# A change to a kernel

A Trainium2 kernel in Tile. Each change is traced through the code before it is run; then its result is given, and at the end why.

## The inputs

From the reference program:

~~~python
D_MODEL = 1024
BATCH = 1
SEQ = 256
DEPTH = 2
HEAD_DIM = 64
N_RET_HEADS = 6
N_ATTN_HEADS = 6
N_GMLP_GROUPS = 4
GMLP_GROUP_DIM = 64
RET_WIDTH = N_RET_HEADS * HEAD_DIM
ATTN_WIDTH = N_ATTN_HEADS * HEAD_DIM
GMLP_WIDTH = N_GMLP_GROUPS * GMLP_GROUP_DIM
MIX_WIDTH = RET_WIDTH + ATTN_WIDTH + GMLP_WIDTH
IN_PROJ_WIDTH = 4 * RET_WIDTH + 3 * ATTN_WIDTH + 2 * GMLP_WIDTH
RET_CHUNK = 128
GMLP_CHUNK = 128
DILATED_PATTERNS = ((128, 1), (512, 4), (2048, 16))
ROPE_THETA = 10000.0
FFN_HIDDEN = ((8 * D_MODEL + 3 * 256 - 1) // (3 * 256)) * 256
EPS = 1e-6
DEPTH_2 = 1
GRID_W = 64
CTX_LEN = 256
SSD_EXPAND = 2
D_INNER = SSD_EXPAND * D_MODEL
SSD_HEADDIM = 64
SSD_HEADS = D_INNER // SSD_HEADDIM
SSD_GROUPS = 4
SSD_STATE = 128
SSD_CONV = 5
SSD_CHUNK = 128
D_BC = SSD_GROUPS * SSD_STATE
D_XBC = D_INNER + 2 * D_BC
POOL_WINDOWS = (2, 4, 8, 16)
POOL_WIDTH = D_MODEL
POOL_GROUPS = len(POOL_WINDOWS)
POOL_GROUP_DIM = POOL_WIDTH // POOL_GROUPS
MOE_GROUPS = 4
def setup_inputs(seed=0):
    out = dict(first_inputs(seed))
    for name, value in second_inputs(seed + 1).items():
        if name != "x":
            out[name + "_2"] = value
    return out
def setup_inputs(seed=0):
    import zlib
    import numpy as np
    out = dict(_drawn_inputs(seed))
    spreads = {}
    factors = {'ctx_2': 8.0,
     'c_ctx_2': 8.0,
     'b_gate_2': 6.802,
     'conv_b_2': 57.187,
     'd_skip_2': 64.0,
     'ssd_norm_g_2': 5.235,
     'ln2_b_2': 2.971,
     'b_router_group_2': 20.561,
     'b_router_expert_2': 8.0}
    for name, (base, spread) in spreads.items():
        noise = np.random.default_rng([zlib.crc32(name.encode()), seed]).standard_normal(out[name].shape)
        drawn = base * np.exp(spread * noise) if base else spread * noise
        out[name] = __import__('jax').numpy.asarray(drawn.astype(out[name].dtype))
    for name, factor in factors.items():
        out[name] = (out[name] * factor).astype(out[name].dtype)
    return out
~~~

## The kernel

This version passes the check below. Parts that the changes do not touch are left out, as marked.

~~~python
import math
from contextlib import ExitStack
import numpy as np
import concourse.bass as bass
import concourse.tile as tile
from concourse import mybir
F32 = mybir.dt.float32
F32R = mybir.dt.float32r
I32 = mybir.dt.int32
AF = mybir.ActivationFunctionType
OP = mybir.AluOpType
AX = mybir.AxisListType
PSUM = bass.MemoryType.PSUM
P = 128
S = 256
D = 1024
DEPTH = 2
NH = 6
HD = 64
FFN = 2816
NJ = FFN // P
EPS1 = 1e-6
EPS2 = 1e-5
ALPHA = 2.0 ** 0.25
NE = 32
CAP = 64
RING = 5
NSPL = 4
NA4 = 18
NA2 = 5
# ... lines 31 to 37 stand in the diff
YS = (1.5, 2.0, 1.5, 1.0, 1.5, 1.5, 1.5, 1.5, 1.5, 1.5)
VBB_AT = (2, 3, 5, 7)
# ... lines 40 to 45 stand in the diff
V_GFFN = 16
V_BS = 32
V_CW = 40
V_CB = 160
V_BG = 184
V_PS = 200
V_NG = 208
V_C = 224
V_LG = 240
V_LB = 248
V_N = 256
C_UF = 0
C_UB = 128
C_SF = 256
C_SB = 384
C_INV = 512
C_ID = 544
C_IO64 = 672
C_IO8 = 736
C_N = 744
R_DTB = 0
R_ALOG = 64
R_DSK = 128
R_BR = 160
R_N = 196
def consts():
    p = np.arange(P)
    c = np.zeros((P, C_N), np.float32)
    c[:, C_ID:C_ID + P] = np.eye(P)
    c[:, C_UF:C_UF + P] = p[:, None] <= p[None, :]
    c[:, C_UB:C_UB + P] = p[:, None] >= p[None, :]
    c[:, C_SF:C_SF + P] = p[:, None] > p[None, :]
    c[:, C_SB:C_SB + P] = p[:, None] < p[None, :]
    t = np.arange(S)[:, None]
    s = np.arange(S)[None, :]
# ... lines 81 to 166 left out
Z_ORDER = ("aq", "ak", "gg", "av", "rq", "rk", "rv", "rg")
# ... lines 168 to 170 left out
        self.gen, self.due, self.after, self.done = gen, 0.0, None, False
class Pair:
    def __init__(self, hi, lo):
        self.hi, self.lo = hi, lo
    def h(self, k):
        return self.hi[k // 4][:, k % 4, :]
    def l(self, k):
        return self.lo[k // 4][:, k % 4, :]
    def two(self, k):
        a = k % 4
        return self.hi[k // 4][:, a:a + 2, :], self.lo[k // 4][:, a:a + 2, :]
class Emit:
    def __init__(self, ctx, tc, A, out):
# ... lines 184 to 201 left out
        self.hip = ec(tc.tile_pool(name="hip", bufs=NSPL))
        self.lop = ec(tc.tile_pool(name="lop", bufs=NSPL))
# ... lines 204 to 226 left out
    def spawn(self, gen):
        t = Task(gen)
        self.tasks.append(t)
        self.step(t)
        return t
# ... lines 232 to 250 left out
    def join(self, t):
        while not t.done:
            due = [x for x in self.tasks if x.after is None or x.after.done]
            x = min(due, key=lambda x: x.due)
            self.clk = max(self.clk, x.due)
            self.step(x)
# ... lines 257 to 262 left out
    def tr(self, out, src, ident=None):
# ... lines 264 to 270 left out
    def start_plan(self, plan):
        self.plan = plan
        self.start_experts()
        self.il = self.live = self.isp = self.half_i = self.nsp = 0
        self.iu = 0
        self.ready_halves, self.pending_lo = [], []
        self.loaded = {}
        self.pump_loads()
    def pump_loads(self):
        while self.il < len(self.plan) and self.live < RING:
            kind, key, src, n = self.plan[self.il]
            raw = self.rawp.tile([P, 2048], F32, tag="raw", name=f"raw_{self.il}")
            self.nc.sync.dma_start(raw[:, :n], src)
            self.loaded[self.il] = raw
            self.il += 1
            self.live += 1
        while self.il == len(self.plan) and self.live < RING and RING_A <= self.rr < RING_A + RING:
            self.prefetch()
            self.live += 1
    def pump(self):
        self.pump_loads()
        while self.pending_lo:
            lo, src, hi, eng = self.pending_lo.pop(0)
            eng.tensor_tensor(lo, src, hi.bitcast(F32), op=OP.subtract)
        while self.nsp < NSPL:
            while self.isp < len(self.plan) and self.plan[self.isp][0] == "raw":
                self.isp += 1
            if self.isp >= len(self.plan) or self.isp not in self.loaded:
                break
            kind, key, src, n = self.plan[self.isp]
            raw = self.loaded[self.isp]
            h = n // 2
            self.n += 1
            hi = self.hip.tile([P, 1024], F32R, tag="hi", name=f"hi_{self.n}")[:, :h]
            lo = self.lop.tile([P, 1024], F32R, tag="lo", name=f"lo_{self.n}")[:, :h]
            s = raw[:, self.half_i * h:(self.half_i + 1) * h]
            if key[0] == "vo":
                sv = s.rearrange("p (k n) -> p k n", n=512)
# ... lines 309 to 315 stand in the diff
            if self.half_i == 2:
                self.half_i = 0
                del self.loaded[self.isp]
                self.isp += 1
                self.live -= 1
                self.pump_loads()
    def half(self, key, i):
        self.pump()
        if any(p[2] is self.ready_halves[0][2] for p in self.pending_lo):
            self.pump()
        k, j, hi, lo = self.ready_halves.pop(0)
        assert (k, j) == (key, i), (k, j, key, i)
        return hi, lo
    def done(self, n=1):
        self.nsp -= n
    def raw(self, key):
        while self.plan[self.iu][1] != key:
            assert self.plan[self.iu][0] != "raw", (self.plan[self.iu][1], key)
            self.iu += 1
        if self.iu not in self.loaded:
            self.pump_loads()
        t = self.loaded.pop(self.iu)
        self.iu += 1
        return t
    def raw_done(self):
        self.live -= 1
        self.pump_loads()
    def ps(self, pool):
        self.n += 1
        return pool.tile([P, 512], F32, tag=pool.name, name=f"{pool.name}{self.n}_{self.ph}")
    def pA(self):
        return self.ps(self.pa)
    def pB(self):
        return self.ps(self.pb)
    def pT(self):
        return self.ps(self.pt)
    def a4(self, name, dt=F32):
        self.n += 1
        return self.ar.tile([P, 1024], dt, tag="a4", name=f"{name}_{self.n}")
    def b4(self, name):
        self.n += 1
        return self.ar2.tile([P, 1024], F32, tag="b4", name=f"{name}_{self.n}")
    def m(self, n=512, dt=F32):
        self.n += 1
        return self.mp.tile([P, 512], dt, tag="m", name=f"m_{self.n}")[:, :n]
    def small(self, a, b=None):
        self.n += 1
        v = self.smp.tile([P, 16], F32, tag="sm", name=f"sm_{self.n}")[:, :a * (b or 1)]
        return v if b is None else v.rearrange("p (a b) -> p a b", b=b)
    def quarter(self, name, dt=F32R):
        return self.a4(name, dt).rearrange("p (k s) -> p k s", k=4)
    def pair(self, name):
        return Pair([self.quarter(name + "h"), self.quarter(name + "h")],
                    [self.quarter(name + "l"), self.quarter(name + "l")])
    def split(self, src, hi, lo):
        self.nc.scalar.activation(hi, src, AF.Copy)
        self.nc.vector.tensor_tensor(lo, src, hi.bitcast(F32), op=OP.subtract)
# ... lines 373 to 383 stand in the diff
        return [[self.x[t][:, n * 512:(n + 1) * 512] for n in range(2)] for t in range(2)]
    def natural(self, X, ps, key, n, kh, first, last):
        for i in range(2):
            hi, lo = self.half(key, i)
            for t in range(2):
                sl = slice(t * P, (t + 1) * P)
                for k in range(2):
                    kk = 4 * kh + 2 * i + k
                    c = slice(k * n, (k + 1) * n)
                    self.mm3(ps[t], X.h(kk)[:, sl], X.l(kk)[:, sl], hi[:, c], lo[:, c],
                             first and i == 0 and k == 0, last and i == 1 and k == 1)
            self.done()
    def natural_last(self, X, ps, key, n, kh):
        w = [self.half(key, i) for i in range(2)]
        for t in range(2):
            sl = slice(t * P, (t + 1) * P)
            for k in range(4):
                hi, lo = w[k // 2]
                c = slice((k % 2) * n, (k % 2 + 1) * n)
                self.mm3(ps[t], X.h(4 * kh + k)[:, sl], X.l(4 * kh + k)[:, sl], hi[:, c], lo[:, c], False, k == 3)
        self.done(2)
    def columns(self, ps, key, i, xs):
        hi, lo = self.half(key, i)
        n = len(xs)
        for k, (xh, xl) in enumerate(xs):
            c = slice(k * P, (k + 1) * P)
            self.mm3(ps, hi[:, c], lo[:, c], xh, xl, k == 0, k == n - 1)
        self.done()
    def transposes(self, src, k0):
        ps = self.pT()
        for k in range(2):
            for t in range(2):
                self.tr(ps[:, k * 256 + t * P:k * 256 + (t + 1) * P], src[t][:, (k0 + k) * P:(k0 + k + 1) * P])
        return ps.rearrange("p (k s) -> p k s", k=2)
    def scaled_split(self, ps, X, o, g):
# ... lines 419 to 423 left out
    def transpose_scaled(self, src, X, gcol, k0=0, k1=8, dst0=None):
# ... lines 425 to 429 left out
    def make_plan(self):
        A = self.A
        p = []
        def w(key, src, n=2048):
            p.append(("w", key, src, n))
        def r(key, src, n=2048):
            p.append(("raw", key, src, n))
        def ada(i):
            r(("ada", i), A["vada"][i // 8, i % 8])
        def fill(i):
            for f in FILLS[i]:
                w(("cx", f), A["vx"][f])
        def down(l, jj):
            w(("wdn", l, jj), A["wdn"][l, jj])
        for l in range(DEPTH):
            u = 0
            for nm in Z_ORDER:
                for kh in range(2):
                    if nm == "gg":
                        w(("z", l, nm, kh), A["wzb"][l, kh])
                    else:
                        w(("z", l, nm, kh), A["wza"][l, Z_INDEX[nm], kh], 1536)
# ... lines 452 to 470 left out
        for k, u in MIX_ORDER:
# ... lines 472 to 475 left out
            else:
                w(("vb" if u >= 8 else "vx", u), A["vx"][u])
# ... lines 478 to 492 left out
        return p
    def rope_tables(self):
        nc, per = self.nc, self.pr
        pf = self.small(2)
        nc.vector.tensor_copy(pf, self.pos)
        def t2():
            return self.m(64).rearrange("p (t i) -> p t i", t=2)
        ang, nf, w = t2(), t2(), t2()
        for t in range(2):
            nc.vector.tensor_scalar(ang[:, t, :], self.cst[:, C_INV:C_INV + 32], pf[:, t:t + 1], None, op0=OP.mult)
        ni = per.tile([P, 2, 32], I32, name="ni")
        nc.vector.tensor_scalar(nf, ang, 1.0 / (2.0 * math.pi), None, op0=OP.mult)
        nc.vector.tensor_copy(ni, nf)
        nc.vector.tensor_copy(nf, ni)
        c1 = 6.28125
        c2 = math.floor((2 * math.pi - c1) * 2 ** 21) / 2 ** 21
        c3 = 2 * math.pi - c1 - c2
        yield 0.5
        for c in (c1, c2, c3):
            nc.vector.scalar_tensor_tensor(ang, nf, -c, ang, op0=OP.mult, op1=OP.add)
        yield 0.5
        lim = 3.1415925
        self.cs = per.tile([P, 2, 2, 2, 32], F32, name="cos_sin")
        self.csr = per.tile([P, 2, 2, 2, 32], F32, name="cos_sin_r")
        for off, i in ((math.pi / 2, 0), (0.0, 1)):
            v = t2()
            nc.vector.tensor_scalar(v, ang, off, None, op0=OP.add)
            for s in (1.0, -1.0):
                nc.vector.tensor_scalar(w, v, s * math.pi, -s * 2.0 * math.pi,
                                        op0=OP.is_gt if s > 0 else OP.is_lt, op1=OP.mult)
                nc.vector.tensor_tensor(v, v, w, op=OP.add)
                yield 0.2
            nc.vector.tensor_scalar(v, v, -lim, lim, op0=OP.max, op1=OP.min)
            yield 0.5
            for j in range(2):
# ... lines 528 to 534 stand in the diff
            sl = slice(n * 512, (n + 1) * 512)
            for t in range(2):
                o = self.m()
                nc.vector.scalar_tensor_tensor(o, ps[t][n], s1[:, t:t + 1], g[:, sl], op0=OP.mult, op1=OP.mult)
                (nc.gpsimd, nc.vector)[t].tensor_tensor(self.x[t][:, sl], self.x[t][:, sl], o, op=OP.add)
            yield YP[1]
    def gain_row(self, row):
        g = self.a4("gain")
        self.nc.gpsimd.dma_start(g, self.A["rows"][row:row + 1, :].partition_broadcast(P))
# ... lines 544 to 550 stand in the diff
        for t in range(2):
            nc.vector.tensor_scalar(xn[t], self.x[t], s1[:, t:t + 1], None, op0=OP.mult)
        yield YP[3]
        yield from self.transpose_scaled(xn, hx, V_GFFN + 8 * l)
# ... lines 555 to 566 stand in the diff
    def rope(self, ps, dst):
        nc = self.nc
        rot = [self.m(384), self.m(384)]
        for t in range(2):
            tmp = self.m(384)
            pv, rv, tv = (a.rearrange("p (h e i) -> p h e i", h=NH, e=2) for a in (ps[t], rot[t], tmp))
            nc.vector.tensor_tensor(rv, pv, self.csr[:, t, 0][:, None].to_broadcast([P, NH, 2, 32]), op=OP.mult)
            for e in range(2):
                nc.vector.tensor_tensor(tv[:, :, e, :], pv[:, :, 1 - e, :],
                                        self.csr[:, t, 1, e][:, None, :].to_broadcast([P, NH, 32]), op=OP.mult)
            nc.gpsimd.tensor_tensor(rot[t], rot[t], tmp, op=OP.add)
        yield 4.0
        for p0, np_ in ((0, 2), (2, 1)):
            pt = self.pT()
            for p in range(np_):
                for t in range(2):
                    self.tr(pt[:, p * 256 + t * P:p * 256 + (t + 1) * P], rot[t][:, (p0 + p) * P:(p0 + p + 1) * P])
            nc.scalar.activation(dst[:, p0:p0 + np_, :], pt[:, :np_ * 256].rearrange("p (a s) -> p a s", a=np_), AF.Copy)
            yield 0.8
    def group_norm(self, dst, src, t, ng, wait, first=0.0):
        nc = self.nc
        if first:
            yield first
        m, r = self.small(t, ng), self.small(t, ng)
        sv = self.m(t * ng * 64).rearrange("p (t g d) -> p t g d", t=t, g=ng)
        nc.vector.tensor_reduce(m, src, axis=AX.X, op=OP.add)
        nc.vector.tensor_scalar(m, m, 1.0 / 64.0, None, op0=OP.mult)
        nc.vector.tensor_tensor(src, src, m[:, :, :, None].to_broadcast([P, t, ng, 64]), op=OP.subtract)
        nc.scalar.activation(sv, src, AF.Square)
        yield wait[0]
        nc.vector.tensor_reduce(r, sv, axis=AX.X, op=OP.add)
        self.rstd(r.rearrange("p t g -> p (t g)"), r.rearrange("p t g -> p (t g)"), 1.0 / 64.0, EPS1, t * ng)
        yield wait[1]
        nc.vector.tensor_tensor(dst, src, r[:, :, :, None].to_broadcast([P, t, ng, 64]), op=OP.mult)
    def weigh(self, py, j, sT, v, h):
# ... lines 602 to 607 left out
    def retention(self, qT, kT, vv, tv, ry):
        nc = self.nc
        def scores(p):
# ... lines 611 to 616 left out
            for i in range(2):
# ... lines 618 to 623 left out
                cur.append((sT, h))
# ... lines 625 to 628 left out
        py = None
        for p in range(3):
# ... lines 631 to 637 left out
            if p > 0:
                h0, nh = (0, 4) if p == 1 else (4, 2)
                for t in range(2):
                    nc.scalar.activation(ry[:, t, h0:h0 + nh, :], py[:, t, 0:nh, :], AF.Copy)
                rn = ry[:, :, h0:h0 + nh, :]
                self.trn.append(self.spawn(self.group_norm(rn, rn, 2, nh, (1.0, 1.5), 1.0)))
    def attention(self, qT, kT, v, tv, Y):
        nc = self.nc
        mx, den = self.small(2, NH), self.small(2, NH)
        def scores(p):
# ... lines 648 to 653 left out
            for i in range(2):
# ... lines 655 to 661 left out
                cur.append((s, h))
# ... lines 663 to 680 left out
        py = None
        for p in range(3):
# ... lines 683 to 692 left out
            for s, h in cur:
                pts.append((turn(s), h))
# ... lines 695 to 698 left out
            if p > 0:
                h0, nh = (0, 4) if p == 1 else (4, 2)
                for t in range(2):
                    nc.vector.tensor_tensor(Y[t][:, Y_ATT + h0 * 64:Y_ATT + (h0 + nh) * 64].rearrange("p (h d) -> p h d", h=nh),
                                            py[:, t, 0:nh, :], den[:, t, h0:h0 + nh, None].to_broadcast([P, nh, 64]), op=OP.mult)
            yield 0.5
    def gmlp(self, l, ps, Y):
# ... lines 706 to 709 left out
        for t in range(2):
            nc.scalar.activation(gv[:, t].rearrange("p g d -> p (g d)"), ps[t][:, 256:512], AF.Gelu_apprx_tanh,
                                 scale=self.rs[:, t:t + 1])
            nc.scalar.activation(u[:, t, :], ps[t][:, 0:256], AF.Gelu_apprx_tanh, scale=self.rs[:, t:t + 1])
        yield 1.5
        yield from self.group_norm(vg.rearrange("p g t d -> p t g d"), gv, 2, 4, (3.0, 4.0))
# ... lines 716 to 718 left out
            self.mm(pm[:, g * 128:(g + 1) * 128], self.wsT[:, (l * 4 + g) * P:(l * 4 + g + 1) * P],
                    vg[:, g].rearrange("p t d -> p (t d)"))
        yield 0.5
        for g in range(4):
            c = V_BS + l * 4 + g
            for t in range(2):
                nc.vector.scalar_tensor_tensor(Y[t][:, Y_GM + g * 64:Y_GM + (g + 1) * 64],
                                               pm[:, g * 128 + t * 64:g * 128 + (t + 1) * 64],
                                               self.vec[:, c:c + 1], u[:, t, g * 64:(g + 1) * 64],
                                               op0=OP.add, op1=OP.mult)
    def layer(self, l):
        nc = self.nc
        self.ph = "z%d" % l
        hx = self.hx
        Y = [self.a4("Y"), self.a4("Y")]
        g = self.gain_row(l)
        qk, tq, vv = {}, {}, {}
        u = 0
        yx = Pair([], [])
        def y_front():
            yield ta
            yield tg
            yx.hi.append(self.quarter("yh"))
            yx.lo.append(self.quarter("yl"))
            for k0 in (0, 2):
                ps = self.transposes(Y, k0)
                self.split(ps, *yx.two(k0))
                yield 0.5
        def y_back():
            yield tr
            yx.hi.append(self.quarter("yh"))
            yx.lo.append(self.quarter("yl"))
            for k0, h0, h1 in ((4, 0, 4), (6, 4, 6)):
                yield self.trn[h0 // 4]
                for t in range(2):
# ... lines 754 to 760 stand in the diff
        for nm in Z_ORDER:
            n = 512 if nm == "gg" else 384
            ps = [self.pA()[:, :n], self.pA()[:, :n]]
            for kh in range(2):
                self.natural(hx, ps, ("z", l, nm, kh), n, kh, kh == 0, kh == 1)
# ... lines 766 to 771 stand in the diff
            elif nm[1] == "v":
                vv[nm] = self.a4(nm)[:, :768].rearrange("p (t d) -> p t d", t=2)
                for t in range(2):
                    nc.scalar.activation(vv[nm][:, t, :], ps[t], AF.Copy, scale=self.rs[:, t:t + 1])
            elif nm == "gg":
                tg = self.spawn(self.gmlp(l, ps, Y))
            else:
                srg, th = [self.m(384), self.m(384)], [self.m(384), self.m(384)]
                for t in range(2):
                    nc.scalar.activation(th[t], ps[t], AF.Tanh, scale=self.rsh[:, t:t + 1])
                    nc.scalar.activation(srg[t], ps[t], AF.Copy, scale=self.rsh[:, t:t + 1])
                for t in range(2):
                    nc.vector.scalar_tensor_tensor(srg[t], th[t], 1.0, srg[t], op0=OP.add, op1=OP.mult)
            if nm == "av":
                def att():
                    yield tq["ak"]
                    yield from self.attention(qk["aq"], qk["ak"], vv["av"], tq["ak"], Y)
                ta = self.spawn(att())
            if nm == "rk":
                ry = self.a4("ry")[:, :768].rearrange("p (t h d) -> p t h d", t=2, h=NH)
                trv = Task(None)
                self.trn = []
                def ret():
                    yield tq["rk"]
                    yield ta
                    yield from self.retention(qk["rq"], qk["rk"], vv, trv, ry)
                tr = self.spawn(ret())
            if nm == "rv":
                trv.done = True
                tf = self.spawn(y_front())
        self.ph = "wo%d" % l
        self.cxs = self.cxs if l else None
        tc = self.spawn(self.ctx_prep()) if l == 0 else None
        self.join(tf)
        tb = self.spawn(y_back())
# ... lines 807 to 815 left out
        self.join(tb)
        self.natural(yx, [po[0][0], po[1][0]], ("wo", l, 0, 1), 512, 1, False, True)
        self.natural_last(yx, [po[0][1], po[1][1]], ("wo", l, 1, 1), 512, 1)
        if tc is not None:
            self.join(tc)
# ... lines 821 to 823 left out
        def chain():
            yield from self.post_add(po, g)
            yield from self.ffn_norm(l, hx)
        t = self.spawn(chain())
        self.fill(2 * l)
        self.join(t)
        self.hold = False
        pf = [[self.pA() for _ in range(2)] for _ in range(2)]
        def down(jj, last=False):
            key = ("wdn", l, jj)
            if last:
                w = [self.half(key, kt) for kt in range(2)]
            for a in range(2):
                if not last:
                    w = {a: self.half(key, a)}
# ... lines 839 to 848 left out
                self.done(2)
        fs = {}
        g = self.gain_row(2 + l)
        xs = [(hx.h(k), hx.l(k)) for k in range(8)]
        for j in range(NJ):
            pg, pu = self.pB()[:, :256], self.pB()[:, :256]
            self.columns(pg, ("wgu", l, j), 0, xs)
            f = self.m()
            nc.scalar.activation(f[:, 0:256], pg, AF.Tanh, scale=0.5)
            nc.vector.scalar_tensor_tensor(f[:, 0:256], f[:, 0:256], 1.0, pg, op0=OP.add, op1=OP.mult)
            self.columns(pu, ("wgu", l, j), 1, xs)
            nc.vector.scalar_tensor_tensor(f[:, 256:512], f[:, 0:256], 0.5, pu, op0=OP.mult, op1=OP.mult)
            fr = self.m(dt=F32R)
            self.split(f[:, 256:512], fr[:, 0:256], fr[:, 256:512])
            fs[j] = (fr[:, 0:256], fr[:, 256:512])
            if j % 2 == 1 and j < 16:
                self.ada_step()
            if j % 2 == 0 and 2 <= j:
                down(j // 2 - 1)
        down(NJ // 2 - 1, True)
        return pf, g
    def start(self):
        nc, A = self.nc, self.A
        self.hx = self.pair("h")
        self.ada_start()
        self.join(self.spawn(self.transpose_scaled(self.x, self.hx, V_GMIX)))
        self.pump()
        self.pump()
        self.masks = [self.b4("dm"), self.b4("dm")]
        self.dmask = lambda h: self.masks[h // 4][:, (h % 4) * 256:(h % 4 + 1) * 256]
        self.ab = self.masks[1][:, 512:896]
        self.wsT = self.b4("wsT")
        nc.scalar.dma_start(self.cst[:, C_UF:C_INV], A["cst"][:, C_UF:C_INV])
        nc.scalar.dma_start(self.wsT, A["wsT"])
        nc.scalar.dma_start(self.masks[1][:, :896], A["dmask"][:, 1024:1920])
# ... lines 884 to 896 stand in the diff
            pf, g = self.layer(l)
            self.hx = self.pair("h")
            def chain():
                yield from self.post_add(pf, g)
                if l + 1 < DEPTH:
                    yield from self.z_norm(l + 1, self.hx)
                else:
                    yield from self.mix_input(self.hx)
            self.hold = True
            t = self.spawn(chain())
            self.fill(2 * l + 1)
            self.join(t)
            self.hold = False
    def ada_start(self):
        nc, A, per = self.nc, self.A, self.pr
        self.modT = per.tile([P, 2, 4, 4], F32, name="modT")
        self.csil = per.tile([P, 8, 32], F32, name="csil")
        nc.gpsimd.memset(self.csil, 0.0)
        th = self.small(8)
        for i in range(2):
            c = self.vec[:, V_C + 8 * i:V_C + 8 * i + 8]
            nc.scalar.activation(th, c, AF.Tanh, scale=0.5)
            nc.vector.scalar_tensor_tensor(self.csil[:, :, i], th, 1.0, c, op0=OP.add, op1=OP.mult)
        nc.vector.tensor_scalar(self.csil, self.csil, 0.5, None, op0=OP.mult)
        self.ada_i = 0
        self.ada_row(0)
    def ada_row(self, r):
        self.modrow = self.m()
        self.nc.vector.memset(self.modrow, 0.0)
        for j in range(4):
            self.nc.scalar.dma_start(self.modrow[32 * j:32 * j + 2], self.A["bada"][j, :, r])
    def ada_step(self):
        nc = self.nc
        r, k = divmod(self.ada_i, 8)
        raw = self.raw(("ada", self.ada_i))
        ps = self.pT()
# ... lines 933 to 935 left out
        nc.vector.tensor_tensor(self.modrow, self.modrow, ps, op=OP.add)
        self.ada_i += 1
        if k == 7:
            if r == 0:
                self.spawn(self.mod_columns(self.modrow))
# ... lines 941 to 948 left out
        src = self.md_dram[r:r + 1, j // 512:j // 512 + 2, :].rearrange("a j n -> a (j n)")
# ... lines 950 to 960 left out
    def dt_raw(self, xs, key):
        ps = self.pB()[:64, :S]
        for i in range(2):
            hi, lo = self.half(key, i)
            for k in range(4):
                c = slice(k * 64, (k + 1) * 64)
                self.mm3(ps, hi[:, c], lo[:, c], *xs[4 * i + k], i == 0 and k == 0, i == 1 and k == 3)
# ... lines 968 to 975 left out
        ps = self.pT()
# ... lines 977 to 998 left out
        self.nc.scalar.activation(b[:, 0:256], ps, AF.Copy)
        self.nc.scalar.activation(b[:, 256:512], b[:, 0:256], AF.Identity, scale=self.vec[:, V_CW + ct * 5 + 2:V_CW + ct * 5 + 3],
                                  bias=self.vec[:, V_CB + ct:V_CB + ct + 1])
        return b
    def conv_rest(self, b, ct, dst=None, wait=YC):
        nc = self.nc
        u, acc = b[:, 0:256], b[:, 256:512]
        for k in (0, 1, 3, 4):
            d = k - 2
            o0, o1 = max(0, -d), S - max(0, d)
            w = self.vec[:, V_CW + ct * 5 + k:V_CW + ct * 5 + k + 1]
            nc.vector.scalar_tensor_tensor(acc[:, o0:o1], u[:, o0 + d:o1 + d], w, acc[:, o0:o1], op0=OP.mult, op1=OP.add)
        yield wait[0]
        nc.scalar.activation(u, acc, AF.Tanh)
        yield wait[1]
        nc.vector.scalar_tensor_tensor(acc if dst is None else dst, u, 1.0, acc, op0=OP.add, op1=OP.mult)
        yield wait[2]
        return acc
    def halve_conv(self):
        v = self.vec[:, V_CW:V_PS]
        self.nc.vector.tensor_scalar(v, v, 0.5, None, op0=OP.mult)
    def fill(self, i):
        ph, self.ph = self.ph, "cx"
        for f in FILLS[i]:
            self.ctx_unit(f)
        self.ph = ph
    def ctx_prep(self):
        nc = self.nc
        nc.sync.dma_start(self.sg_dram.rearrange("b r q t -> (b r) (q t)"), self.A["cseg"])
        raw = self.raw("ctxT")
        rv = raw.rearrange("p (k s) -> p k s", k=8)
        mT = self.modT[:, 1].rearrange("p j t -> p (j t)")
        X = self.pair("c")
        self.cdt = None
        self.cbn = self.b4("cbn").rearrange("p (t g n) -> p t g n", t=2, g=4)
# ... lines 1034 to 1045 stand in the diff
            yield 0.5
# ... lines 1047 to 1053 stand in the diff
            self.mm(o, self.cst[:, C_SF:C_SF + P], a[:, t, 0:32], True, t == 1)
            if t == 0:
                self.mm(o, self.ones, a[:, 1, 0:32], False, True)
            o = ps[:, t * 64 + 32:t * 64 + 64]
            self.mm(o, self.cst[:, C_SB:C_SB + P], a[:, t, 32:64], True, t == 0)
            if t == 1:
                self.mm(o, self.ones, a[:, 0, 32:64], False, True)
        nc.scalar.activation(self.cwt, ps[:, :128].rearrange("p (t h) -> p t h", t=2), AF.Exp)
        nc.vector.tensor_tensor(self.cwt, self.cwt, dt, op=OP.mult)
    def ctx_unit(self, u):
        for i in range(2):
            ps = self.pB()[:, :256]
            self.columns(ps, ("cx", u), i, self.cxs)
            self.cq.append((2 * u + i, self.conv_start(ps, 2 * u + i)))
    def ctx_rows(self):
        nc = self.nc
        while sum(self.cn.values()) < 20:
            if self.hold or not self.cq:
                yield 1.0
                continue
            ct, b = self.cq.pop(0)
            xT = yield from self.conv_rest(b, ct, None, YB)
            pt = self.pT()
            for t in range(2):
                self.tr(pt[:, t * P:(t + 1) * P], xT[:, t * P:(t + 1) * P])
            pv = pt[:, :256].rearrange("p (t c) -> p t c", t=2)
            if ct >= 16:
                nc.scalar.activation(self.cbn[:, :, ct - 16, :], pv, AF.Copy)
            else:
                xw = self.m().rearrange("p (t d h e) -> p t d h e", t=2, d=2, h=2)
                for d in range(2):
                    wv = self.cwt[:, :, d * 32 + 2 * ct:d * 32 + 2 * ct + 2]
                    nc.vector.tensor_tensor(xw[:, :, d], pv.rearrange("p t (h e) -> p t h e", h=2),
                                            wv[:, :, :, None].to_broadcast([P, 2, 2, 64]), op=OP.mult)
                yield 3.0
# ... lines 1089 to 1096 left out
    def mix_input(self, hx):
        nc = self.nc
        mT = self.modT[:, 0].rearrange("p j t -> p (j t)")
        lo = None
        for k0 in range(0, 8, 2):
# ... lines 1102 to 1106 left out
            hi, l = hx.two(k0)
            nc.scalar.activation(hi, tv, AF.Copy)
            if lo:
                nc.vector.tensor_tensor(*lo, op=OP.subtract)
            lo = l, tv, hi.bitcast(F32)
            yield 1.0
        nc.vector.tensor_tensor(*lo, op=OP.subtract)
    def ssd_prep(self, pd):
# ... lines 1115 to 1126 left out
        yield from self.dt_a(pd, dt, a)
        yield 9.0
        ps = self.pT()
# ... lines 1130 to 1142 left out
        ps = self.pT()
# ... lines 1144 to 1152 left out
    def ssd(self, g, tx):
        nc, cst, m = self.nc, self.cst, self.m
        h0 = 8 * g
# ... lines 1156 to 1173 left out
        ps = self.pT()
# ... lines 1175 to 1184 left out
        for d in range(2):
            (nc.vector, nc.gpsimd)[d].tensor_tensor(
                xd[d].rearrange("p (c h e) -> p c h e", c=2, h=8), xs.rearrange("p c (h e) -> p c h e", h=8),
                dt[:, :, d * 32 + h0:d * 32 + h0 + 8, None].to_broadcast([P, 2, 8, 64]), op=OP.mult)
        yield 1.0
        s1 = self.a4("s1").rearrange("p (d x) -> p d x", d=2)
        xt = [m(), m()]
        for d in range(2):
            o = 128 + 32 * d + h0
# ... lines 1194 to 1217 left out
        def cross(c, d):
            cs = slice(c * P, (c + 1) * P)
            po = self.pA()
            self.mm(po, CT[:, g, cs], (s0 if c == d else s1)[:, d])
            tmp = m()
            o = c * 64 + d * 32 + h0
# ... lines 1224 to 1226 left out
        def skip(c):
            nc.gpsimd.tensor_tensor(v8(acc[c]), v8(xs[:, c]), hb(self.rsm[:, R_DSK + h0:R_DSK + h0 + 8]), op=OP.mult)
# ... lines 1229 to 1233 left out
        for d in range(2):
            o = 192 + 32 * d + h0
            nc.gpsimd.tensor_tensor(v8(s1[:, d]), v8(s0[:, d]), hb(ex[:, o:o + 8]), op=OP.mult)
        yield YS[2]
        masks(1)
        py = self.pA()
# ... lines 1240 to 1244 left out
        for d in range(2):
            pst = self.pA()
            self.mm(pst, bn[:, d, :], xt[d])
            nc.vector.tensor_tensor(s1[:, d], s1[:, d], pst, op=OP.add)
# ... lines 1249 to 1258 left out
        py = self.pA()
# ... lines 1260 to 1274 left out
    def mix(self):
# ... lines 1276 to 1284 left out
        def xbc(u):
            for i in range(2):
                ct = 2 * u + i
                ps = self.pB()[:, :256]
                self.columns(ps, ("vb" if u >= 8 else "vx", u), i, xs8)
                def rows(ct, b):
                    yield 0.4
                    if ct >= 16:
                        yield from self.conv_rest(b, ct, (bt, cT)[(ct - 16) // 4][:, ct % 4, :])
                        return
                    xT = yield from self.conv_rest(b, ct)
# ... lines 1296 to 1300 left out
                tx[ct] = self.spawn(rows(ct, self.conv_start(ps, ct)))
        pzs = {}
        def z_unit(u):
# ... lines 1304 to 1319 left out
            self.tz[g] = self.spawn(gate())
        self.tz = {g: Task(None) for g in range(4)}
        for k, u in MIX_ORDER:
            if k == "d":
                tdt = self.spawn(self.ssd_prep(self.dt_raw(xs8, "vdt")))
# ... lines 1325 to 1332 left out
            if u < 8 and u % 2:
                g = u // 2
                deps = [tdt] + [tx[4 * g + i] for i in range(4)] + [tx[16 + g], tx[20 + g]]
                self.tssd[g] = self.spawn(self.ssd(g, deps))
# ... lines 1337 to 1374 left out
        def ya_steps():
            for g in range(4):
                yield self.tssd[g]
                yield 1.0
                ya.hi.append(self.quarter("ah"))
                ya.lo.append(self.quarter("al"))
# ... lines 1381 to 1384 left out
            s1 = self.small(2)
            nc.vector.tensor_reduce(s1, self.ss, axis=AX.X, op=OP.add)
            self.rstd(s1, s1, 1.0 / 2048.0, EPS2, 2)
            dg = m(S)
            for t in range(2):
                nc.vector.tensor_scalar(dg[:, t * P:(t + 1) * P], self.ident, s1[:, t:t + 1], None, op0=OP.mult)
# ... lines 1391 to 1396 left out
        ty = self.spawn(ya_steps())
        tc = self.spawn(self.expert_columns())
        tp = self.spawn(pool_steps())
        for j in range(8):
# ... lines 1401 to 1406 left out
            if j == 1:
                self.join(tp)
# ... lines 1409 to 1420 left out
        self.join(ty)
        self.join(tc)
        self.ph = "br"
        mx = self.pair("mx")
        for j in range(8):
# ... lines 1426 to 1428 left out
            for i in range(2):
                hi, lo = self.half(("vba", j), i)
                for k in range(8):
                    kk = 8 * i + k
                    c = slice(k * P, (k + 1) * P)
                    self.mm3(pr, hi[:, c], lo[:, c], ya.h(kk), ya.l(kk), kk == 0, kk == 15)
# ... lines 1435 to 1447 left out
        for t in range(2):
            for n in range(2):
                xv = self.x[t][:, n * 512:(n + 1) * 512]
                hi, lo = ax[t, n] = self.m(dt=F32R), self.m(dt=F32R)
                nc.scalar.activation(hi, xv, AF.Copy, scale=ALPHA)
                nc.vector.scalar_tensor_tensor(lo, xv, ALPHA, hi.bitcast(F32), op0=OP.mult, op1=OP.subtract)
# ... lines 1454 to 1462 left out
        for t in range(2):
            sl = slice(t * P, (t + 1) * P)
            for n in range(2):
                for k in range(4):
                    hi, lo = w[2 * n + k // 2]
                    c = slice((k % 2) * 512, (k % 2 + 1) * 512)
                    self.mm3(po[t][n], mx.h(4 + k)[:, sl], mx.l(4 + k)[:, sl], hi[:, c], lo[:, c], False, k == 3)
# ... lines 1470 to 1501 left out
    def stats_begin(self, src):
        st = self.small(2, 6)
        self.nc.vector.bn_stats(st[:, 0, :], src)
        return st
    def stats_end(self, st, src, neg=True):
        nc = self.nc
        mv, nm = self.small(2), self.small(1)
# ... lines 1509 to 1517 left out
        nc.gpsimd.tensor_tensor(nm, m, r, op=OP.mult)
        return nm, r
    def expert_input(self, po):
# ... lines 1521 to 1536 left out
        for t in range(2):
            st.append(self.stats_begin(po[t][0]))
            nc.scalar.activation(x[t][:, c[0]], po[t][0], AF.Copy)
            nc.vector.tensor_copy(x[t][:, c[1]], po[t][1])
            sc.append(self.stats_end(st[t], po[t][1]))
# ... lines 1542 to 1545 left out
        for t in range(2):
            nm, r = sc[t]
            nc.vector.tensor_scalar(x[t], x[t], r, nm, op0=OP.mult, op1=OP.add)
            nc.scalar.activation(self.nh[t], x[t], AF.Copy)
            nc.vector.scalar_tensor_tensor(rb[:, t], self.wsum, nm, self.rsm[:, R_BR:R_BR + 36], op0=OP.mult, op1=OP.add)
# ... lines 1551 to 1563 left out
    def route(self, ps, rb, sc):
# ... lines 1565 to 1567 left out
        gl, el = self.small(2, 4), m(64)
# ... lines 1569 to 1573 left out
        v = [self.small(8), self.small(8)]
        o = [m(64).rearrange("p (r e) -> p r e", e=8) for _ in range(2)]
        c, b = m(64).rearrange("p (r e) -> p r e", e=8), self.small(8)
        io = self.io8[:, None, :].to_broadcast([P, 8, 8])
        gmx, cg, bg, og = self.small(2), self.small(2, 4), self.small(2), self.small(2, 4)
# ... lines 1579 to 1603 left out
        ps = self.pT()
# ... lines 1605 to 1614 left out
        ge, pg, w1, w2, d8 = self.small(2, 4), self.small(2), self.small(2), self.small(2), self.small(2, 4)
# ... lines 1616 to 1626 left out
        for oi, w in zip(o, (w1, w2)):
            ww = self.small(2, 4)
# ... lines 1629 to 1631 left out
        mx = self.small(1)
# ... lines 1633 to 1655 left out
    def start_experts(self):
        a, hl = (self.ar, "a4"), ((self.hip, "hi"), (self.lop, "lo"))
        self.ring = [(a, a)] * RING_A + [(self.rawp,)] * RING + [hl] * NSPL + [(a, a)] * RING_B
        self.rr = 0
        self.moe_plan = [(nm, e, hf) for e0 in range(0, NE, 2)
                         for nms in (("weg", "weu"), ("wed",)) for hf in range(2) for nm in nms for e in (e0, e0 + 1)]
        self.im = 0
        self.moe_q = []
    def prefetch(self, n=1):
        for _ in range(n):
            nm, e, hf = self.moe_plan[self.im]
            self.im += 1
            self.moe_q.append(self.fetch(self.A[nm][e, hf]))
# ... lines 1669 to 1695 left out
    def moe(self):
# ... lines 1697 to 1708 left out
        for q in range(8):
# ... lines 1710 to 1714 left out
            for pr in range(2):
# ... lines 1716 to 1725 left out
                gs = self.small(1)
# ... lines 1727 to 1729 left out
                for hf in range(2):
                    for nm, pp in (("weg", pg), ("weu", pu)):
# ... lines 1732 to 1757 left out
                for n in range(2):
# ... lines 1759 to 1768 left out
                    else:
                        yh, yl = m(dt=F32R), m(dt=F32R)
                        self.split(yg, yh, yl)
                        ye.append((yh, yl))
# ... lines 1773 to 1775 left out
        with self.tc.If(n > CAP):
# ... lines 1777 to 1780 left out
            self.finish(self.x_halves(), rows)
# ... lines 1782 to 1791 left out
    def overflow(self, n, r):
# ... lines 1793 to 1795 left out
        def weight(nm, e, i, k):
            w = m()
            nc.sync.dma_start(w, A[nm][bass.ds(e, 1), i].rearrange("a p n -> p (a n)")[:, k * 512:(k + 1) * 512])
# ... lines 1799 to 1801 left out
        with tc.For_i(0, NE, 1) as e:
# ... lines 1803 to 1807 left out
            pc, gc = self.small(2), self.small(2)
# ... lines 1809 to 1831 left out
            gs = self.small(1)
            nc.vector.tensor_copy(gs[0:64], pgs[0:64, 0:1])
            pg, pu = self.pB(), self.pB()
            for nm, pp in (("weg", pg), ("weu", pu)):
                for kk in range(8):
                    w = weight(nm, e, kk // 4, kk % 4)
# ... lines 1838 to 1871 left out
def kernel(**inputs):
    import concourse.bacc as bacc
    from concourse.bass_utils import run_bass_kernel_spmd
    nc = bacc.Bacc("TRN2", target_bir_lowering=False, num_devices=1)
    arrays, A = {}, {}
    for name, a in prep(inputs).items():
        key = f"in_{name}_dram"
        arrays[key] = a
        A[name] = nc.dram_tensor(key, a.shape, mybir.dt.from_np(a.dtype), kind="ExternalInput").ap()
# ... lines 1881 to 1885 left out
~~~

## The check

Each version is built for the chip and then run in the instruction-level simulator with its race detector on. The run must end, and the outputs must be finite and agree with the reference within bounds. A version can fail by a data race, a semaphore race, a deadlock, NaN or inf, wrong values, a read of memory that it has not written, or a refusal by the build. The simulator fills memory that was never written with NaN and refuses most reads of bytes that still belong to an earlier tile. Tile gives a tile its slot at its first write; tiles of one tag take their slots in the order in which the code first writes them, while other ready work may be reordered; a deadlock over slots is found when the kernel is built.

## Change 1, to the kernel above

~~~diff
--- before.py
+++ after.py
@@ -31,7 +31,7 @@
 NM = 11
 RING_A = 4
 RING_B = 3
-POOL_LO = ("cx", "vb")
+POOL_LO = (("cx", 1), ("vb", 1))
 YC = (4.0, 1.5, 1.5)
 YB = (6.0, 3.0, 3.0)
 YP = (2.3, 2.2, 1.5, 3.0)
@@ -40,6 +40,9 @@
 BR_A = (1, 3)
 MIX_ORDER = tuple((c[0], int(c[1:])) for c in "x8 x9 x10 d0 x11 x0 x1 z0 z1 x2 x3 z2 z3 x4 x5 z4 z5 x6 x7 z6 z7".split())
 YD = 1.5
+YX = (3.0, 1.0, 1.5, 8.0)
+YR = (2.0,2.0)
+YQ = (1.5, 1.5, 2.0, 1.5)
 Z_CHUNKS = (("aq", 1536), ("ak", 1920), ("av", 2304), ("rq", 0), ("rk", 384), ("rv", 768), ("rg", 1152))
 Y_ATT, Y_GM, Y_RET = 0, 384, 640
 V_GMIX = 0
@@ -309,7 +312,7 @@
                 g = self.gate_row[:, key[1] * 512:(key[1] + 1) * 512]
                 self.nc.gpsimd.tensor_tensor(sv, sv, g[:, None, :].to_broadcast([P, 2, 512]), op=OP.mult)
             self.nc.scalar.activation(hi, s, AF.Copy)
-            self.pending_lo.append((lo, s, hi, self.nc.gpsimd if key[0] in POOL_LO and self.half_i else self.nc.vector))
+            self.pending_lo.append((lo, s, hi, self.nc.gpsimd if (key[0], self.half_i) in POOL_LO else self.nc.vector))
             self.ready_halves.append((key, self.half_i, hi, lo))
             self.nsp += 1
             self.half_i += 1
@@ -373,11 +376,12 @@
     def rstd(self, out, ssq, scale, eps, n):
         self.nc.vector.tensor_scalar(out, ssq, scale, eps, op0=OP.mult, op1=OP.add)
         self.nc.gpsimd.tensor_tensor(out, out, self.neg_half[:, :n], op=OP.pow)
-    def sumsq(self, src):
+    def sumsq(self, src, wait):
         ss, s1, junk = self.small(2, 2), self.small(2), self.m()
         for t in range(2):
             for n in range(2):
                 self.nc.scalar.activation(junk, src[t][n], AF.Square, accum_out=ss[:, t, n:n + 1])
+        yield wait
         self.nc.vector.tensor_tensor(s1, ss[:, :, 0], ss[:, :, 1], op=OP.add)
         return s1
     def x_halves(self):
@@ -528,7 +532,7 @@
                 nc.scalar.activation(self.cs[:, :, i, j, :], v, AF.Sin, scale=-1.0 if j == 0 and i == 1 else 1.0)
     def post_add(self, ps, g):
         nc = self.nc
-        s1 = self.sumsq(ps)
+        s1 = yield from self.sumsq(ps, YQ[0])
         self.rstd(s1, s1, 1.0 / D, EPS1, 2)
         yield YP[0]
         for n in range(2):
@@ -544,7 +548,7 @@
         return g
     def ffn_norm(self, l, hx):
         nc = self.nc
-        s1 = self.sumsq(self.x_halves())
+        s1 = yield from self.sumsq(self.x_halves(), YQ[1])
         self.rstd(s1, s1, 1.0 / D, EPS1, 2)
         yield YP[2]
         xn = [self.a4("xn"), self.a4("xn")]
@@ -555,12 +559,13 @@
     def z_norm(self, l, hx):
         nc = self.nc
         yield from self.transpose_scaled(self.x, hx, V_GMIX + 8 * l)
-        self.z_scales()
+        self.tzs = self.spawn(self.z_scales())
     def z_scales(self):
         nc = self.nc
-        self.rs = self.sumsq(self.x_halves())
+        self.rs = yield from self.sumsq(self.x_halves(), YQ[2])
+        self.rsh = self.small(2)
         self.rstd(self.rs, self.rs, 1.0 / D, EPS1, 2)
-        self.rsh = self.small(2)
+        yield YQ[3]
         nc.vector.tensor_scalar(self.rsh, self.rs, 0.5, None, op0=OP.mult)
         for t in range(2):
             nc.vector.tensor_scalar(self.csr[:, t], self.cs[:, t], self.rs[:, t:t + 1], None, op0=OP.mult)
@@ -754,7 +759,7 @@
                     (nc.vector, nc.gpsimd)[t].tensor_tensor(
                         Y[t][:, Y_RET + h0 * 64:Y_RET + h1 * 64].rearrange("p (h d) -> p h d", d=64), ry[:, t, h0:h1],
                         srg[t][:, h0 * 64:h1 * 64].rearrange("p (h d) -> p h d", d=64), op=OP.mult)
-                yield 1.0
+                yield YR[h0 // 4]
                 ps = self.transposes(Y, k0)
                 self.split(ps, *yx.two(k0))
                 yield 0.5
@@ -766,6 +771,8 @@
                 if l == 0 and 3 <= u < 11:
                     self.ada_step()
                 u += 1
+            if nm == "aq":
+                self.join(self.tzs)
             if nm[1] in "qk":
                 qk[nm] = self.a4(nm)[:, :768].rearrange("p (a s) -> p a s", a=3)
                 tq[nm] = self.spawn(self.rope(ps, qk[nm]))
@@ -884,13 +891,16 @@
         nc.scalar.dma_start(self.masks[0], A["dmask"][:, 0:1024])
         nc.scalar.dma_start(self.rsm, A["rsm"].partition_broadcast(P))
         nc.scalar.dma_start(self.vr, A["vr"])
+        def tables():
+            yield from self.rope_tables()
+            yield from self.z_scales()
         def rest():
-            yield from self.rope_tables()
-            self.z_scales()
+            yield self.tzs
             self.halve_conv()
             yield 4.0
             wv = self.wsT.rearrange("p (g t) -> p g t", t=P)
             nc.gpsimd.tensor_tensor(wv, wv, self.cst[:, C_UF:C_UF + P][:, None, :].to_broadcast([P, 8, P]), op=OP.mult)
+        self.tzs = self.spawn(tables())
         self.spawn(rest())
     def first_block(self):
         for l in range(DEPTH):
@@ -1034,12 +1044,13 @@
         self.cwt = self.pr.tile([P, 2, 64], F32, name="cwt")
         self.cq, self.hold, self.cn = [], True, {g: 0 for g in range(6)}
         self.spawn(self.ctx_rows())
+        yield YX[0]
         for k in range(8):
             nc.vector.tensor_scalar(rv[:, k, :], rv[:, k, :], mT[:, 8 + k:9 + k], mT[:, k:k + 1], op0=OP.mult, op1=OP.add)
             if k % 4 == 3:
-                yield 1.5
+                yield YX[1]
                 self.split(rv[:, k - 3:k + 1, :], X.hi[k // 4], X.lo[k // 4])
-                yield 2.0
+                yield YX[2]
         self.raw_done()
         self.cxs = [(X.h(k), X.l(k)) for k in range(8)]
         while self.cdt is None:
@@ -1047,7 +1058,7 @@
         b = self.m(256)
         dt, a = (b[:, i * 128:(i + 1) * 128].rearrange("p (t h) -> p t h", t=2) for i in range(2))
         yield from self.dt_a(self.cdt, dt, a)
-        yield 5.0
+        yield YX[3]
         ps = self.pT()
         for t in range(2):
             o = ps[:, t * 64:t * 64 + 32]
~~~

### Trace

1. Hunks in order. `POOL_LO` becomes pairs of key and half. `YX`, `YR`, `YQ` are new constants. The engine test in `pump` uses the pair. `sumsq` gains `wait` and a `yield`, touching tags "sm" and "m". `post_add`, `ffn_norm` and `z_scales` take it by `yield from`. `z_norm` spawns `z_scales` as `self.tzs`. `z_scales` allocates `rsh` earlier and adds a yield. `y_back` yields `YR[h0 // 4]`. `layer` joins `self.tzs` at "aq". `start` splits `rest` into `tables` and `rest`. `ctx_prep` has new waits `YX[0..3]`.

2. Does the `pump` test pick other engines? The old test was `key[0] in POOL_LO and self.half_i`, with `half_i` 0 or 1. ("cx",0) gave Vector and gives Vector; ("cx",1) and ("vb",1) gave Pool and give Pool; a "vx" half gives Vector in both. The assignment is identical.

3. Is `sumsq` still called as a plain function anywhere? The printed callers are `s1 = yield from self.sumsq(ps, YQ[0])`, `yield from self.sumsq(self.x_halves(), YQ[1])` and `self.rs = yield from self.sumsq(..., YQ[2])`. Each passes two arguments and sits in a generator; `return s1` delivers the tile. The later layer norms use `stats_begin`, so they are not callers. A call inside an omitted line cannot be excluded.

4. Are `post_add` and `ffn_norm` driven as generators? Both already contained yields and are consumed by `yield from` in `chain`. `post_add` reads `ps[t][n]` by four ScalarE Squares, one accumulating column each: t=0,n=0 into `ss[:,0,0:1]`, up to t=1,n=1 into `ss[:,1,1:2]`. After the 1.5 wait Vector adds columns 0 and 1, all four written. The PSUM tiles are still referenced by the later `scalar_tensor_tensor`, so no later tile receives their slots in the interval.

5. Does any write to `self.x` slip into the new intervals? In `chain`, `post_add` ends before `ffn_norm` or `z_norm` starts, because they are in one generator. The spawned `z_scales` emits its Squares on x at spawn, since `spawn` calls `self.step(t)`. The next writer of x is the `post_add` of the next layer, after the join at "aq". The values are those intended.

6. Who sets `self.rs`, `self.rsh` and `self.csr` before their first read? In layer 0, `tables` runs `rope_tables` and then `z_scales`. In layer 1, `z_norm` spawns `z_scales`. In `layer` the line `if nm == "aq": self.join(self.tzs)` stands before `self.rope(ps, qk[nm])`, the first reader of `csr`. Readers of `rs` come later ("gg" in `gmlp`, "av", "rv"), as does "rg" for `rsh`. "aq" is first in `Z_ORDER`. The new join makes the order certain in emission, so Tile tracks every dependency.

7. `rsh` is requested before `rstd` and first written after `yield YQ[3]`. The slot comes at that first write, so the early request costs nothing. `rstd` writes `rs` on Vector then Pool; the write of `rsh` reads `rs` afterwards. No unwritten read appears.

8. Could `self.tzs` be missing or stale? In `start`, `self.tzs = self.spawn(tables())` precedes `self.spawn(rest())`, and `rest` evaluates `yield self.tzs` at its first step, hence with the name set. In layer 1, `z_norm(1)` runs within `chain`, and `self.join(t)` returns only after that reassignment. `join` skips tasks whose `after` is not done, so `rest` cannot run early.

9. `rest` masks `wsT` in place and must precede `gmlp`'s matmul. Suppose `tables` ends at clock T. `rest` emits `halve_conv` about then and the mask after `yield 4.0`, at about T+4. "gg" is reached after "ak", past T; `gmlp` then yields 1.5 and the `group_norm` waits 3.0 and 4.0, so its matmuls come no earlier than T+8.5. `join` picks the minimum `due`; the mask leads. The stepping rule in lines 232 to 250 is left out.

10. `halve_conv` must precede the first `conv_start`. The first is in `self.fill(0)`, after the joins of `tf`, `tb` and `tc`; `rest` became ready around the "aq" join. That is a long margin, so the taps and biases are halved in time.

11. `YR[h0 // 4]`: h0 is 0 then 4, giving indices 0 and 1 of two. `transposes(Y, k0)` still follows the Y products in the same generator. Legal.

12. `ctx_prep`: waits before the first split total 3.0+1.0 = 4.0, formerly 1.5; before the second 6.5, formerly 5.0; the end at 8.0, formerly 7.0. `mT` comes from `mod_columns`, spawned at the eighth `ada_step` (u = 10), so a later read is no less safe. `self.cxs` appears 1.0 later. The setter of `cdt`, presumably in lines 807 to 815, is left out; it must use `cxs`, which `layer` sets to None first. Whether it waits is not visible. `ctx_prep` itself loops on `cdt`, and `join(tc)` precedes `fill(0)`.

13. Could slots deadlock? For "a4" (18) around that moment: hx 4, Y 2, gain 1, ry 1, yx 4, c 4 make 16; the retention inputs rq, rk, rv would reach 19 if all were live together. The c quarters are first written at the splits, now later than before, giving retention more time to emit its last reads. `xn` comes after `join(tb)` and `join(tc)`. This moves away from the hazard.

14. For "m" (11): in `tables` ang, nf, w, two v, modrow and junk are 7, and the first rope cannot start before the join. In layer 1 junk is written and finished by ScalarE at spawn, needing no later instruction. For "sm", rs and rsh lived through the layer already; the count of its slots is left out, but ss dies at the add.

15. Does the early end of `chain` at l=0 release something too soon? `self.hold = False` now comes while `z_scales` may be waiting, so `ctx_rows` may interleave. It uses `cq` tiles, pT and "m", none of which `z_scales` still needs after its Squares. `hx` is complete, because `transpose_scaled` is consumed before the spawn.

16. Weighing: the edits are changes in emission timing, with a join added where delayed values are first used. Remaining doubt lies in the omitted lines 807 to 815 and the "sm" slot count, where a deadlock would be the likeliest failure. The riskiest new access is `rope` reading `csr` after the now split `z_scales`; `self.join(self.tzs)` closes it. The forecast is a pass.

Verdict before the run: it passes the check (chance of passing: 85 in 100).

### Result

The version passed the check.

## Why change 1 passed

A near version read memory that it had not written, or went out of bounds:

~~~text
RuntimeError: Attempt to read data for sbuf tensor cos_sin_r_246 (id: 51) accessed memory that's uninitialized
~~~

From that version to this one:

~~~diff
--- before.py
+++ after.py
@@ -772,5 +772,5 @@
                     self.ada_step()
                 u += 1
-            if nm == "aq" and l:
+            if nm == "aq":
                 self.join(self.tzs)
             if nm[1] in "qk":
@@ -892,11 +892,14 @@
         nc.scalar.dma_start(self.rsm, A["rsm"].partition_broadcast(P))
         nc.scalar.dma_start(self.vr, A["vr"])
-        def rest():
+        def tables():
             yield from self.rope_tables()
             yield from self.z_scales()
+        def rest():
+            yield self.tzs
             self.halve_conv()
             yield 4.0
             wv = self.wsT.rearrange("p (g t) -> p g t", t=P)
             nc.gpsimd.tensor_tensor(wv, wv, self.cst[:, C_UF:C_UF + P][:, None, :].to_broadcast([P, 8, P]), op=OP.mult)
+        self.tzs = self.spawn(tables())
         self.spawn(rest())
     def first_block(self):
~~~

The change splits `z_scales` at yields, so the write of `self.csr` is emitted some time after the task starts. Tile orders accesses by what the code has already emitted: a read emitted before its write gets no dependency on it. The reader is `self.rope(ps, qk[nm])`, spawned for "aq", whose first operation multiplies by `self.csr[:, t, 0]`.

What keeps it right is `if nm == "aq": self.join(self.tzs)`, placed just before that spawn. In layer 0 `self.tzs` is `tables()`, which runs `rope_tables` and then `z_scales`; in layer 1 it is the task that `z_norm` spawns. Either way every `csr` write is in the program before the first read.

The near version had `if nm == "aq" and l:`, so layer 0 did not join, and its table work ran inside `rest` with no handle. The message names the tensor, `cos_sin_r_246`, as uninitialized at a read. The reading instruction is not named; `rope` in layer 0 is the likely one. The lines that differ are the `and l` and the separate `tables` task assigned to `self.tzs`.

The rule comes from the code and the message: emission order decides. In the passing kernel before the change `rest` also had no join. There `z_scales` had no yields, so `csr` was written as soon as `rope_tables` ended, early enough by task timing alone.

On a chip. No chip run of this version is shown, and a pass in the simulator leaves that open.

The trace in hindsight. Step 6 decided it: it names `rope` as the first reader of `csr` and closes on the unconditional join, the line the near version weakened. Step 8 supports it by finding `self.tzs` set before use.

Step 13 adds up to 19 only "if all were live together", which the printed code rules out: its 16 counts hx 4, Y 2, gain 1, ry 1, yx 4 and c 4, and three more make 19 against `NA4 = 18`, but `yield tr` puts the second two yx quarters after retention, so with those inputs live yx holds 2 and the sum is 17.

Steps 3, 9, 12 and 14 rest partly on left-out lines: other `sumsq` callers, the stepping rule, the setter of `cdt`, the "sm" slots. The pass settles these for the simulator.

To carry over. When a plain call that writes a table becomes a generator with yields, check that every task which reads the table makes its first read after a join on the writer or a `yield` on its task, in each layer and on the first trip too.
